# Transformer block with dilated attention, gated convolution and a feed-forward part

A Trainium2 kernel in Tile, and a series of changes to it. Each change is traced through the code, then its result is given.

The kernel normalizes and transposes the input into `hTh` and `hTl`, a float32r high part and remainder, and builds most float32 products from three float32r matmuls. Gated convolution inputs 2 to 7 and the convolution gates come from a seven-product block scheme run by `weave`; three groups of four attention heads follow, with the remaining convolutions between them, then the merge, the projections and the feed-forward part. TensorE accumulates in the PSUM tags `"pp"`, `"ps"`, `"pt"` and `"po"`, ScalarE and VectorE split and evacuate, and DMAs move weights and spill intermediates to DRAM. Long-lived operands share the 32 `"d"` slots, and split weights rotate through seven `"wh"` and `"wl"` slots fed by three `"wr"` slots. Tile derives all waits from tile accesses, and the pools `pre`, `att` and `mid` are opened one after another on the same space.

## The inputs

The reference program's inputs, by name, type and shape:

~~~text
x: float32 [1, 1024, 1024]
w_in: float32 [1, 1024, 8704]
b_gate: float32 [1, 2048]
rel_bias: float32 [32, 12]
w_attn_out: float32 [1, 512, 1024]
conv_dw_w: float32 [1, 31, 1024]
conv_dw_b: float32 [1, 1024]
conv_ln_g: float32 [1, 1024]
conv_ln_b: float32 [1, 1024]
conv_pw_w: float32 [1, 1024, 1024]
w_out: float32 [1, 1024, 1024]
norm_mix_pre: float32 [1, 1024]
norm_mix_post: float32 [1, 1024]
norm_ffn_pre: float32 [1, 1024]
norm_ffn_post: float32 [1, 1024]
w_up: float32 [1, 1024, 5632]
ffn_conv_w: float32 [1, 3, 5632]
ffn_conv_b: float32 [1, 5632]
w_down: float32 [1, 2816, 1024]
~~~

## The kernel

This version passes the check below. Parts that the changes do not touch are left out, as marked.

~~~python
import math
from contextlib import ExitStack
import numpy as np
import concourse.bass as bass
import concourse.tile as tile
from concourse import mybir
from concourse.masks import make_identity
from concourse._compat import with_exitstack
F32 = mybir.dt.float32
F32R = mybir.dt.float32r
I32 = mybir.dt.int32
AF = mybir.ActivationFunctionType
ALU = mybir.AluOpType
AX = mybir.AxisListType
P = 128
S = 1024
D = 1024
KC = D // P
NT = S // P
NH = 4
HD = 128
DFF = 2816
NF = DFF // P
TAPS = 31
RMS_EPS = 1e-6
LN_EPS = 1e-5
MASK = 1e30
LAG = 2000
QSCALE = HD ** -0.5
DILATION = (1, 4, 16)
BW = (384, 384, 256)
BOFF = (0, 384, 768)
BCOLS = 1024
def t5_bucket(dist):
    dist = np.asarray(dist)
    d = np.maximum(dist, 1).astype(np.float32)
    large = 16 + (np.log(d / np.float32(16)) / np.float32(math.log(2048 / 16)) * np.float32(16)).astype(np.int32)
    return np.where(dist < 16, dist, np.minimum(large, 31))
# ... lines 39 to 54 left out
def score_tiles(g):
    out = []
    for n in range(NT):
        first = n == 0 if g == 0 else n % 2 == 0 if g == 1 else True
        if first:
            out.append((n * P, P, P if g < 2 else 0))
        else:
            out.append(((n - 1) * P, 2 * P, 0))
    return out
@with_exitstack
def trunk_kernel(ctx: ExitStack, tc: tile.TileContext, a, out):
    nc = tc.nc
    PSUM = bass.MemoryType.PSUM
    const = ctx.enter_context(tc.tile_pool(name="const", bufs=1))
    wpool = ctx.enter_context(tc.tile_pool(name="wpool", bufs=1))
    dpool = ctx.enter_context(tc.tile_pool(name="dpool", bufs=32))
    psum = ctx.enter_context(tc.tile_pool(name="psum", bufs=1, space=PSUM))
    dram = ctx.enter_context(tc.tile_pool(name="dram", bufs=1, space=bass.MemoryType.DRAM))
    def pp_tile():
        return psum.tile([P, S], F32, tag="pp", name="pp", bufs=2)
    banks = [0]
    def ps_tile(shape=(P, 512), tag=None):
        if tag is None:
            tag = ("ps", "pt", "ps", "po")[banks[0] % 4]
            banks[0] += 1
        return psum.tile(list(shape), F32, tag=tag, name=tag, bufs=2 if tag == "ps" else 1)
    n_tiles = [0]
    def dt(dtype=F32, shape=(P, S)):
        n_tiles[0] += 1
        return dpool.tile(list(shape), dtype, tag="d", name=f"d{n_tiles[0]}", uniquify=True)
    def f(ap):
        return ap.bitcast(F32)
    ident = const.tile([P, P], F32, name="ident")
    make_identity(nc, ident)
    mix_g = const.tile([P, KC], F32, name="mix_g")
    ffn_g = const.tile([P, KC], F32, name="ffn_g")
    conv_w = const.tile([P, KC, TAPS], F32, name="conv_w")
    conv_b = const.tile([P, KC], F32, name="conv_b")
    gate_b = const.tile([P, 2 * KC], F32, name="gate_b")
    ffn_w = const.tile([P, 2 * NF, 3], F32, name="ffn_w")
    ffn_b = const.tile([P, 2 * NF], F32, name="ffn_b")
    def small_loads():
        nc.gpsimd.dma_start(ffn_g, a["ffn_g"])
        nc.gpsimd.dma_start(conv_w, a["conv_w"])
        nc.gpsimd.dma_start(conv_b, a["conv_b"])
        nc.gpsimd.dma_start(gate_b, a["gate_b"])
        nc.gpsimd.dma_start(ffn_w, a["ffn_w"])
        nc.gpsimd.dma_start(ffn_b, a["ffn_b"])
    def rsqrt_of(ss, scale, eps, pool, tag, n=1):
        h = pool.tile([P, n], F32, tag=f"{tag}h", name=f"{tag}h", bufs=2)
        y = pool.tile([P, n], F32, tag=f"{tag}y", name=f"{tag}y", bufs=2)
        t = pool.tile([P, n], F32, tag=f"{tag}t", name=f"{tag}t", bufs=2)
# ... lines 107 to 119 left out
    def transposed(rows, parts, gain, tag=None):
        n = len(rows)
        for k in range(KC):
            pt = ps_tile((P, n, P), tag)
            for t in range(n):
                nc.tensor.transpose(pt[:, t, :], rows[t][:, k * P:(k + 1) * P], ident)
            pt = pt.rearrange("p a b -> p (a b)")
            hi, lo = parts(k)
            nc.scalar.activation(hi, pt, AF.Copy, scale=gain[:, k:k + 1])
            nc.vector.scalar_tensor_tensor(lo, pt, gain[:, k:k + 1], f(hi), op0=ALU.mult, op1=ALU.subtract)
    def split(raw, shape, pool, tag, bufs):
        hi = pool.tile(list(shape), F32R, tag=f"{tag}h", name=f"{tag}h", bufs=bufs)
        lo = pool.tile(list(shape), F32R, tag=f"{tag}l", name=f"{tag}l", bufs=bufs)
        nc.scalar.copy(hi, raw)
        nc.vector.tensor_sub(lo, raw, f(hi))
        return hi, lo
    def load_pair(src, groups):
        res = []
        for g in range(groups):
            raw = wpool.tile([P, 2, 256], F32, tag="wr", name="wr", bufs=3)
            nc.sync.dma_start(raw, src[g])
            res.append(split(raw, (P, 2, 256), wpool, "w", 7))
        return res
    def load_v(g, k):
        raw = wpool.tile([P, NH * HD], F32, tag="wr", name="wr", bufs=3)
        nc.sync.dma_start(raw, a["w_v"][g, k])
        return split(raw, (P, NH * HD), wpool, "w", 7)
    def mm3(ps, lh, ll, rh, rl, first, last):
        nc.tensor.matmul(ps, lh, rh, start=first, stop=False)
        nc.tensor.matmul(ps, lh, rl, start=False, stop=False)
        nc.tensor.matmul(ps, ll, rh, start=False, stop=last)
    def project(w, c, x, ps, halves=(0, 1)):
        nk = 2 * len(w)
        cs = slice(c * P, c * P + P)
        for h in halves:
            for k in range(nk):
                wh, wl = w[k // 2]
                xh, xl = x(k, h)
                mm3(ps[:, h * 512:h * 512 + 512], wh[:, k % 2, cs], wl[:, k % 2, cs], xh, xl, k == 0, k == nk - 1)
    def wsplit(raw):
        return split(raw, (P, 512), wpool, "w", 7)
    WEIGHT = {"P1": "a11", "P2": "a12", "P3": "s4", "P4": "a22", "P5": "s1", "P6": "s2", "P7": "s3"}
    OPERAND = {"P1": "B11", "P2": "B21", "P3": "B22", "P4": "T4", "P5": "T1", "P6": "T2", "P7": "T3"}
    AT = {"P1": 2, "P5": 4, "P2": 7, "P6": 8, "P7": 10, "P3": 12, "P4": 13}
    RAWS = ("a11", "a12", "a21", "a22")
    AHEAD = 5
    LO, HI = slice(0, 512), slice(512, 1024)
    def product(ps, w, X, x, first, last, open_=False):
        for k in range(4):
            cs = slice(k * P, k * P + P)
            xh, xl = X[x, k]
            for n, (wp, xp) in enumerate(((w[0], xh), (w[0], xl), (w[1], xh))):
                nc.tensor.matmul(ps, wp[:, cs], xp, start=first and k == 0 and n == 0,
                                 stop=last and k == 3 and n == 2, skip_group_check=open_)
    class Seven:
        raws = {}
        def __init__(self, src, X, j):
            self.src, self.X, self.j = src, X, j
            self.t = {}
        def load(self, name, q):
            self.t[name] = self.raws[name]()
            nc.sync.dma_start(self.t[name], self.src[q])
        def sum_(self, name, op, a, b):
            self.t[name] = self.sum_tile()
            getattr(nc.gpsimd, op)(self.t[name], self.t[a], self.t[b])
        def split(self, p):
            self.t[p] = wsplit(self.t[WEIGHT[p]])
        def multiply(self, p):
            if p == "P1":
                self.b1, self.b2 = [ps_tile(tag=tag) for tag in (("ps", "ps"), ("pt", "po"))[self.n % 2]]
            b = self.b1 if p in ("P1", "P2", "P3") else self.b2
            product(b, self.t[p], self.X, OPERAND[p], p in ("P1", "P5"), False, True)
# ... lines 192 to 207 left out
        def steps(self):
            yield from ((AT[p], 0, lambda p=p: self.multiply(p)) for p in AT)
            yield from ((AT[p] - AHEAD, 2, lambda p=p: self.split(p)) for p in AT)
            yield from ((AT[p], 5, lambda p=p: self.take(p)) for p in AT)
            for at, name, q in ((-5, "a21", 2), (-5, "a22", 3), (-5, "a11", 0), (0, "a12", 1), (5, "a22", 3)):
                yield at, 1, lambda name=name, q=q: self.load(name, q)
            for at, *args in ((-3, "s1", "tensor_add", "a21", "a22"), (-2, "s3", "tensor_sub", "a11", "a21"),
                              (-1, "s2", "tensor_sub", "s1", "a11"), (3, "s4", "tensor_sub", "a12", "s2")):
                yield at, 3, lambda args=args: self.sum_(*args)
            for at, what in self.after():
                yield at, 4, what
    def weave(pairs, sum_tile, extra=()):
        todo = list((at, rank, -1, what) for at, rank, what in extra)
        for n, pair in enumerate(pairs):
            pair.n, pair.sum_tile = n, sum_tile
            todo += [(7 * n + at, rank, n, what) for at, rank, what in pair.steps()]
        with tc.manual_schedule():
            for *_, what in sorted(todo, key=lambda x: x[:3]):
                what()
    with ExitStack() as mix:
        hTh, hTl = [], []
        def full(xh, xl):
            return lambda k, h: (xh[k][:, h * 512:h * 512 + 512], xl[k][:, h * 512:h * 512 + 512])
        h_in = full(hTh, hTl)
        convn = dram.tile([S, D], F32, name="convn")
        oscr = dram.tile([S, 3, NH, HD], F32, name="oscr")
        mscr = dram.tile([S, 3, NH, 2], F32, name="mscr")
        sigc = dram.tile([KC, P, S], F32, name="sigc")
        vscr = dram.tile([12, BCOLS], F32, name="vscr")
        bscr = dram.tile([12, P, BW[0]], F32, name="bscr")
        cinscr = dram.tile([KC, P, S], F32, name="cinscr")
        def conv_taps(m, cin, acc):
            yield lambda: nc.vector.tensor_scalar(acc, cin[:, 0:S], conv_w[:, m, 0:1], conv_b[:, m:m + 1],
                                                  op0=ALU.mult, op1=ALU.add)
            for k in range(1, TAPS):
                yield lambda k=k: nc.vector.scalar_tensor_tensor(acc, cin[:, k:k + S], conv_w[:, m, k:k + 1], acc,
                                                                 op0=ALU.mult, op1=ALU.add)
        def conv_half(nat, acc, q, tag=None):
            pt = ps_tile((P, 4, P), "pt") if tag is None else pp_tile()[:, 0:512].rearrange("p (a b) -> p a b", b=P)
            for k in range(4):
                nc.tensor.transpose(pt[:, k, :], acc[:, (4 * q + k) * P:(4 * q + k + 1) * P], ident)
            nc.scalar.copy(nat[:, q * 512:(q + 1) * 512], pt.rearrange("p a b -> p (a b)"))
        def conv_store(m, nat):
            nc.gpsimd.dma_start(
                convn.rearrange("(n p) (m c) -> p n m c", p=P, c=P)[:, :, m, :],
                nat[:, 0:S].rearrange("p (n c) -> p n c", c=P))
        with tc.tile_pool(name="pre", bufs=1) as pre:
            def raw_tile():
                return pre.tile([P, 512], F32, tag="wq", name="wq", bufs=2)
            def early_tile():
                return wpool.tile([P, 512], F32, tag="wr", name="wr", bufs=3)
            def u_tile():
                return pre.tile([P, S], F32, tag="u", name="u", bufs=4)
            def cin_tile():
                return pre.tile([P, TAPS - 1 + S], F32, tag="cin", name="cin", bufs=2)
            xt = [dt() for _ in range(NT)]
            for i in range(4):
                nc.sync.dma_start(xt[i], a["x"][i * P:(i + 1) * P, :])
            nc.scalar.dma_start(mix_g, a["mix_g"])
            early = [early_tile()]
            nc.gpsimd.tensor_copy(early[0][0:1, 0:1], xt[3][0:1, 0:1])
            for i in range(4, 8):
                nc.gpsimd.dma_start(xt[i], a["x"][i * P:(i + 1) * P, :])
            small_loads()
            hTh += [dt(F32R) for _ in range(KC)]
            hTl += [dt(F32R) for _ in range(KC)]
            def norm_rows(T0, n):
                rows = xt[T0:T0 + n]
                ss = pre.tile([P, 4], F32, tag="ss", name="ss", bufs=2)
                for t in range(n):
                    sq = dt()
                    nc.scalar.activation(sq, rows[t], AF.Square, accum_out=ss[:, t:t + 1])
                r = rsqrt_of(ss[:, :n], 1.0 / D, RMS_EPS, pre, f"rx{n}", n)
                for t in range(n):
                    if n == 4 and t >= 2:
                        nc.scalar.mul(rows[t], rows[t], r[:, t:t + 1])
                    else:
                        nc.vector.tensor_scalar(rows[t], rows[t], r[:, t:t + 1], None, op0=ALU.mult)
                return rows
            for T0, n in ((0, 2), (2, 2)):
                ts = slice(T0 * P, (T0 + n) * P)
                transposed(norm_rows(T0, n), lambda k: (hTh[k][:, ts], hTl[k][:, ts]), mix_g)
            X = {}
            for k in range(KC):
                for b, h in (("B11", LO), ("B12", HI)) if k < 4 else (("B21", LO), ("B22", HI)):
                    X[b, k % 4] = (hTh[k][:, h], hTl[k][:, h])
            cins = [cin_tile() for _ in range(2)]
            kept = {}
            def glu_plain(h):
                for j in range(2):
                    if j == 0:
                        both = pp_tile()
                        pss = [both[:, LO], both[:, HI]]
                    else:
                        pss = [ps_tile(tag=tag) for tag in (("ps", "ps"), ("pt", "po"))[h]]
                    for c, ps in enumerate(pss):
                        for kh in range(2):
                            key = j, 2 * c + kh
                            if h == 0 or key not in kept:
                                raw = early.pop() if early else early_tile()
                                nc.sync.dma_start(raw, a["w_glu"][key])
                                w = wsplit(raw)
                                if len(kept) < 6:
                                    kept[key] = w
                            else:
                                w = kept[key]
                            product(ps, w, X, ("B11", "B21", "B12", "B22")[2 * h + kh], kh == 0, kh == 1)
                    cs = slice(TAPS - 1 + h * 512, TAPS - 1 + (h + 1) * 512)
                    nc.scalar.activation(cins[j][:, cs], pss[0], AF.Sigmoid)
                    nc.vector.tensor_mul(cins[j][:, cs], pss[1], cins[j][:, cs])
            for cin in cins:
                nc.gpsimd.memset(cin[:, 0:TAPS - 1], 0.0)
            glu_plain(0)
            rows = norm_rows(4, 4)
            def parts(x, hi, lo):
                nc.scalar.copy(hi, x)
                nc.vector.tensor_sub(lo, x, f(hi))
            wide = [u_tile() for _ in range(4)]
            for k in range(4):
                for n, tag in enumerate(("pt", "po")):
                    pt = ps_tile((P, 4, P), tag)
                    c = k + 4 * n
                    for t in range(4):
                        nc.tensor.transpose(pt[:, t, :], rows[t][:, c * P:c * P + P], ident)
                    x = wide[k][:, n * 512:(n + 1) * 512]
                    nc.scalar.activation(x, pt.rearrange("p a b -> p (a b)"), AF.Copy, scale=mix_g[:, c:c + 1])
                    parts(x, hTh[c][:, HI], hTl[c][:, HI])
            def operand(name, k, x):
                t = dt(F32R, (P, 2, 512))
                parts(x, t[:, 0], t[:, 1])
                X[name, k] = (t[:, 0], t[:, 1])
            b12 = [w[:, LO] for w in wide]
            b22 = [w[:, HI] for w in wide]
            sums = [dt() for _ in range(2)]
            sums = [sums[k // 2][:, (LO, HI)[k % 2]] for k in range(4)]
            for k in range(4):
                nc.vector.tensor_sub(sums[k], b12[k], f(X["B11", k][0]))
                nc.vector.tensor_sub(sums[k], sums[k], f(X["B11", k][1]))
                operand("T1", k, sums[k])
            for k in range(4):
                nc.vector.tensor_sub(sums[k], b22[k], sums[k])
                operand("T2", k, sums[k])
            for k in range(4):
                nc.gpsimd.tensor_sub(b12[k], b22[k], b12[k])
                operand("T3", k, b12[k])
            for k in range(4):
                nc.vector.tensor_sub(b22[k], f(X["B21", k][0]), sums[k])
                nc.vector.tensor_add(b22[k], b22[k], f(X["B21", k][1]))
                operand("T4", k, b22[k])
            glu_plain(1)
            class Mix(Seven):
                raws = {"a11": raw_tile, "a12": raw_tile, "a21": early_tile, "a22": early_tile}
                out_tile = staticmethod(u_tile)
            class Glu(Mix):
                def after(self):
                    g = lambda: self.gate
                    return ((13, lambda: nc.scalar.activation(g(), g(), AF.Sigmoid)),
                            (14, lambda: nc.vector.tensor_mul(g(), g(), self.val)),
                            (15, lambda: nc.gpsimd.dma_start(cinscr[self.j], g())))
            class Gates(Mix):
                def open_(self, x, m):
                    nc.scalar.activation(x, x, AF.Sigmoid, bias=gate_b[:, KC + m:KC + m + 1])
                def after(self):
                    m = 2 * self.j
                    return ((13, lambda: self.open_(self.gate, m)),
                            (14, lambda: nc.gpsimd.dma_start(sigc[m], self.gate)),
                            (14, lambda: self.open_(self.val, m + 1)),
                            (15, lambda: nc.gpsimd.dma_start(sigc[m + 1], self.val)))
            extra = []
            acc = [None]
            def conv_start():
                acc[0] = pre.tile([P, S], F32, tag="acc", name="acc", bufs=1)
# ... lines 380 to 387 left out
            weave([Glu(a["w_glu"][m], X, m) for m in range(2, KC)] + [Gates(a["w_gc"][m], X, m) for m in range(4)],
                  lambda: pre.tile([P, 512], F32, tag="ws", name="ws", bufs=4), extra)
        with tc.tile_pool(name="att", bufs=1) as att:
            relb = att.tile([33, 12], F32, name="relb")
            sel = att.tile([33, BCOLS], F32, tag="cin", name="sel", bufs=2)
            vrow = att.tile([12, BCOLS], F32, tag="cin", name="vrow", bufs=2)
# ... lines 394 to 396 left out
            for h in range(2):
                pv = ps_tile()
                nc.tensor.matmul(pv[:12, :], relb, sel[:, h * 512:(h + 1) * 512], start=True, stop=True)
                nc.vector.tensor_copy(vrow[:, h * 512:(h + 1) * 512], pv[:12, :])
            nc.gpsimd.dma_start(vscr, vrow)
            for g in range(3):
                nc.gpsimd.dma_start(
                    bscr[4 * g:4 * g + 4, :, :BW[g]],
                    vscr[4 * g:4 * g + 4, BOFF[g]:BOFF[g] + BW[g]].unsqueeze(1).to_broadcast((4, P, BW[g])))
            ready = []
            def conv(m):
                cin = att.tile([P, TAPS - 1 + S], F32, tag="cin", name="cin", bufs=2)
                acc = att.tile([P, S], F32, tag="acc", name="acc", bufs=2)
                nc.gpsimd.memset(cin[:, 0:TAPS - 1], 0.0)
                nc.gpsimd.dma_start(cin[:, TAPS - 1:], cinscr[m])
                with tc.high_priority(offset=-LAG):
                    for tap in conv_taps(m, cin, acc):
                        tap()
                ready.append((m, cin, acc))
            def conv_out():
                m, nat, acc = ready.pop(0)
                for q in range(2):
                    conv_half(nat, acc, q)
                conv_store(m, nat)
            def perm(ap, g):
                if g == 0:
                    return ap
                r = 4 if g == 1 else 8
                return ap.rearrange("p (i r) -> p r i", r=r)
            def blocks(ap, g):
                if g == 0:
                    return ap
                r = 4 if g == 1 else 8
                return ap.rearrange("p (r i) -> p r i", r=r)
            def values_of(g):
                vt = [dt(F32R, (P, NH, 2, HD)) for _ in range(NT)]
                st = 1 if g == 0 else 4 if g == 1 else 8
                for half in range(2):
                    pv = [pp_tile() for _ in range(2)]
                    for k in range(KC):
                        wh, wl = load_v(g, k)
                        for t4 in range(4):
                            T = half * 4 + t4
                            o = T * P if g == 0 else (T % 2) * 512 + T // 2 if g == 1 else T
                            ps = pv[t4 // 2][:, (t4 % 2) * 512:(t4 % 2) * 512 + 512]
                            sl = slice(o, o + (P - 1) * st + 1, st)
                            nc.tensor.matmul(ps, hTh[k][:, sl], wh, start=k == 0, stop=False)
                            nc.tensor.matmul(ps, hTh[k][:, sl], wl, start=False, stop=False)
                            nc.tensor.matmul(ps, hTl[k][:, sl], wh, start=False, stop=k == KC - 1)
                    for t4 in range(4):
                        src = pv[t4 // 2][:, (t4 % 2) * 512:(t4 % 2) * 512 + 512].rearrange("p (j c) -> p j c", c=HD)
                        dst = vt[half * 4 + t4]
                        tag = ("sn", "pe", "th", "tl")[t4]
                        raw = att.tile([P, 2, 256], F32, tag=tag, name=tag, bufs=2)
                        raw = raw.rearrange("p a (b c) -> p (a b) c", c=HD)
                        nc.scalar.copy(raw, src)
                        nc.scalar.copy(dst[:, :, 0, :], raw)
                        nc.vector.tensor_sub(dst[:, :, 1, :], raw, f(dst[:, :, 0, :]))
                return vt
            def head(g, j, vt, n_out):
                bt = att.tile([P, 256], F32, tag="bias", name="bias", bufs=2)
                bw = 256 if g < 2 else 128
                nc.gpsimd.dma_start(
                    bt[:, 0:bw],
                    bass.AP(tensor=bscr.tensor, offset=bscr[4 * g + j, 0, P - 1].offset,
                            ap=[[BW[0] - 1, P], [1, bw]]))
                w = load_pair(a["w_qk"][g * NH + j], 4)
                pq, pk = pp_tile(), pp_tile()
                qh, ql, kh, kl = (dt(F32R) for _ in range(4))
                project(w, 0, h_in, pq)
                nc.scalar.activation(blocks(qh, g), perm(pq, g), AF.Copy, scale=-QSCALE)
                nc.vector.scalar_tensor_tensor(blocks(ql, g), perm(pq, g), -QSCALE, blocks(f(qh), g),
                                               op0=ALU.mult, op1=ALU.subtract)
                project(w, 1, h_in, pk)
                nc.scalar.copy(blocks(kh, g), perm(pk, g))
                nc.vector.tensor_sub(blocks(kl, g), perm(pk, g), blocks(f(kh), g))
                for _ in range(n_out):
                    conv_out()
                core(g, j, bt, (qh, ql, kh, kl), vt)
            def core(g, j, bt, qk, vt):
                tiles = score_tiles(g)
                steps = list(range(0, NT, 2))
                ost = att.tile([P, NT, HD], F32, tag="ost", name="ost", bufs=2)
                ml = att.tile([P, NT, 2], F32, tag="ml", name="ml", bufs=2)
                def scores(T2):
                    qh, ql, kh, kl = qk
                    ps = ps_tile((P, 2, 256), "ps")
                    for t in range(2):
                        k0, nk, b0 = tiles[T2 + t]
                        qs = slice((T2 + t) * P, (T2 + t + 1) * P)
                        ks = slice(k0, k0 + nk)
                        mm3(ps[:, t, :nk], qh[:, qs], ql[:, qs], kh[:, ks], kl[:, ks], True, True)
                    return ps
                def softmax(T2, ps):
                    sn = att.tile([P, 2, 256], F32, tag="sn", name="sn", bufs=2)
                    pe = att.tile([P, 2, 256], F32, tag="pe", name="pe", bufs=2)
                    for t in range(2):
                        k0, nk, b0 = tiles[T2 + t]
                        nc.vector.tensor_tensor_reduce(
                            out=sn[:, t, :nk], in0=ps[:, t, :nk], in1=bt[:, b0:b0 + nk], scale=1.0,
                            scalar=3e38, op0=ALU.add, op1=ALU.min, accum_out=ml[:, T2 + t, 0:1])
                        nc.scalar.activation(pe[:, t, :nk], sn[:, t, :nk], AF.Exp, bias=ml[:, T2 + t, 0:1],
                                             scale=-1.0, accum_out=ml[:, T2 + t, 1:2])
                    return pe
                def values(T2, pe):
                    idx = [(t, b) for t in range(2) for b in range(tiles[T2 + t][1] // P)]
                    n = len(idx)
                    pt = ps_tile((P, 4, P), "pt")
                    for i, (t, b) in enumerate(idx):
                        nc.tensor.transpose(pt[:, i, :], pe[:, t, b * P:(b + 1) * P], ident)
                    th = att.tile([P, 4, P], F32R, tag="th", name="th", bufs=2)
                    tl = att.tile([P, 4, P], F32R, tag="tl", name="tl", bufs=2)
                    nc.scalar.copy(th[:, :n, :], pt[:, :n, :])
                    nc.vector.tensor_sub(tl[:, :n, :], pt[:, :n, :], f(th[:, :n, :]))
                    po = ps_tile((P, 2, 2 * HD), "po")
                    for i, (t, b) in enumerate(idx):
                        kb = tiles[T2 + t][0] // P + b
                        vk = vt[kb][:, j]
                        last = b == tiles[T2 + t][1] // P - 1
                        nc.tensor.matmul(po[:, t, :], th[:, i, :], vk.rearrange("p a c -> p (a c)"),
                                         start=b == 0, stop=False)
                        nc.tensor.matmul(po[:, t, 0:HD], tl[:, i, :], vk[:, 0, :], start=False, stop=last)
                    o = ost[:, T2:T2 + 2, :]
                    nc.scalar.copy(o, po[:, :, 0:HD])
                    nc.vector.tensor_add(o, po[:, :, HD:], o)
                    if T2 == NT - 2:
                        spill()
                def spill():
                    for scr, src in ((oscr, ost), (mscr, ml)):
                        if g == 0:
                            dst = scr.rearrange("(n q) g j e -> q n g j e", q=P)[:, :, g, j, :]
                            nc.gpsimd.dma_start(dst, src)
                        elif g == 1:
                            dst = scr.rearrange("(n q r) g j e -> q r n g j e", n=2, r=4)
                            for r in range(4):
                                nc.gpsimd.dma_start(dst[:, r, :, g, j, :], src[:, 2 * r:2 * r + 2, :])
                        else:
                            dst = scr.rearrange("(q b) g j e -> q b g j e", b=8)[:, :, g, j, :]
                            nc.gpsimd.dma_start(dst, src)
                ps = [scores(st) for st in steps[:2]]
                pe = softmax(steps[0], ps[0])
                for i, st in enumerate(steps):
                    if i + 2 < len(steps):
                        ps.append(scores(steps[i + 2]))
                    nxt = softmax(steps[i + 1], ps[i + 1]) if i + 1 < len(steps) else None
                    values(st, pe)
                    pe = nxt
            convs = {(0, 1): [2], (0, 3): [3], (1, 1): [4], (1, 3): [5], (2, 0): [6], (2, 2): [7]}
            for g in range(3):
                vt = values_of(g)
                for j in range(NH):
                    head(g, j, vt, len(ready) if (g, j) in ((0, 3), (1, 1), (1, 3), (2, 0), (2, 2)) else 0)
                    for m in convs.get((g, j), ()):
                        conv(m)
            ga = {}
            def gates(mp):
                w = load_pair(a["w_gate"][mp], 4)
                for c in range(2):
                    m = 2 * mp + c
                    pg = pp_tile()
                    project(w, c, h_in, pg)
                    ga[m] = dt()
                    nc.scalar.activation(ga[m], pg, AF.Sigmoid, bias=gate_b[:, m:m + 1])
            while ready:
                conv_out()
            mls = att.tile([P, NT, 3, NH, 2], F32, tag="bias", name="mls", bufs=2)
            beta = const.tile([P, NT, 3, NH], F32, name="beta")
            wsum = att.tile([P, NT, NH], F32, name="wsum")
            def weights():
                nc.gpsimd.dma_start(mls, mscr.rearrange("(n q) g j e -> q n g j e", q=P))
                nm, l = mls[:, :, :, :, 0], mls[:, :, :, :, 1]
                nc.vector.tensor_tensor(wsum, nm[:, :, 0], nm[:, :, 1], op=ALU.min)
                nc.vector.tensor_tensor(wsum, wsum, nm[:, :, 2], op=ALU.min)
                for g in range(3):
                    nc.vector.tensor_sub(beta[:, :, g], wsum, nm[:, :, g])
                nc.scalar.activation(beta, beta, AF.Exp)
                for g in range(3):
                    nc.vector.tensor_mul(l[:, :, g], l[:, :, g], beta[:, :, g])
                nc.vector.tensor_add(wsum, l[:, :, 0], l[:, :, 1])
                nc.vector.tensor_add(wsum, wsum, l[:, :, 2])
                nc.vector.reciprocal(wsum, wsum)
                for g in range(3):
                    nc.vector.tensor_mul(beta[:, :, g], beta[:, :, g], wsum)
            weights()
            for mp in range(2):
                gates(mp)
        with tc.tile_pool(name="mid", bufs=1) as mid:
            ln_g = mid.tile([P, KC], F32, name="ln_g")
            ln_b = mid.tile([P, KC], F32, name="ln_b")
            nc.scalar.dma_start(ln_g, a["ln_g"])
            nc.scalar.dma_start(ln_b, a["ln_b"])
            def nat_tile():
                return mid.tile([P, S], F32, tag="nat", name="nat", bufs=5)
            aTh, aTl = [], []
            def merge(n):
                if not aTh:
                    aTh.extend(dt(F32R) for _ in range(NH))
                    aTl.extend(dt(F32R) for _ in range(NH))
                ld = mid.tile([P, 3, NH, HD], F32, tag="ld", name="ld", bufs=3)
                nc.sync.dma_start(ld, oscr[n * P:(n + 1) * P])
                for g in range(3):
                    nc.vector.tensor_mul(ld[:, g], ld[:, g], beta[:, n, g].unsqueeze(2).to_broadcast((P, NH, HD)))
                nc.vector.tensor_add(ld[:, 0], ld[:, 0], ld[:, 1])
                nc.vector.tensor_add(ld[:, 0], ld[:, 0], ld[:, 2])
                pt = ps_tile((P, 4, P))
                for j in range(NH):
                    nc.tensor.transpose(pt[:, j, :], ld[:, 0, j, :], ident)
                cs = slice(n * P, (n + 1) * P)
                for j in range(NH):
                    nc.scalar.copy(aTh[j][:, cs], pt[:, j, :])
                    nc.vector.tensor_sub(aTl[j][:, cs], pt[:, j, :], f(aTh[j][:, cs]))
            for n in range(NT):
                if n % 4 == 0:
                    gates(2 + n // 4)
                merge(n)
            cT = {}
            def norm_half(h):
                nat = []
                for t in range(4 * h, 4 * h + 4):
                    x = nat_tile()
                    nc.sync.dma_start(x, convn[t * P:(t + 1) * P, :])
                    st = mid.tile([P, 2, 6], F32, tag="st", name="st", bufs=2)
                    mv = mid.tile([P, 2], F32, tag="mv", name="mv", bufs=2)
                    for q in range(2):
                        nc.vector.bn_stats(st[:, q, :], x[:, q * 512:(q + 1) * 512])
                    nc.vector.bn_aggr(mv, st)
                    r = rsqrt_of(mv[:, 1:2], 1.0, LN_EPS, mid, "ln")
                    nc.vector.tensor_scalar(x, x, mv[:, 0:1], r, op0=ALU.subtract, op1=ALU.mult)
                    nat.append(x)
                for k in range(KC):
                    pt = ps_tile((P, 4, P))
                    for t in range(4):
                        nc.tensor.transpose(pt[:, t, :], nat[t][:, k * P:(k + 1) * P], ident)
                    s = mid.tile([P, 512], F32, tag="s", name="s", bufs=2)
                    nc.scalar.activation(s, pt.rearrange("p a b -> p (a b)"), AF.Silu,
                                         scale=ln_g[:, k:k + 1], bias=ln_b[:, k:k + 1])
                    cT[k, h] = dt(F32R, (P, 2, 512))
                    nc.scalar.copy(cT[k, h][:, 0], s)
                    nc.vector.tensor_sub(cT[k, h][:, 1], s, f(cT[k, h][:, 0]))
            def y_a(mp):
                w = load_pair(a["w_attn_out"][mp], 2)
                for c in range(2):
                    py = pp_tile()
                    project(w, c, full(aTh, aTl), py)
                    nc.vector.tensor_mul(ga[2 * mp + c], py, ga[2 * mp + c])
            y_a(0)
            norm_half(0)
# ... lines 644 to 647 left out
            mT = {}
            for mp in range(4):
                w = load_pair(a["conv_pw"][mp], 4)
                for c in range(2):
                    m = 2 * mp + c
                    gc = nat_tile()
                    nc.sync.dma_start(gc, sigc[m])
                    py = pp_tile()
# ... lines 656 to 663 left out
        x2s = dram.tile([S, D], F32, name="x2s")
        h2T, X = {}, {}
        tok = ctx.enter_context(tc.tile_pool(name="tok", bufs=1))
        def u_tile():
            return tok.tile([P, S], F32, tag="u", name="u", bufs=6)
        with tc.tile_pool(name="res", bufs=1) as res:
            post = res.tile([P, D], F32, name="post")
            nc.scalar.dma_start(post, a["norm_mix_post"].to_broadcast((P, D)))
            wo = {}
            for q in range(2):
                for k in range(KC):
                    raw = wpool.tile([P, 512], F32, tag="wr", name="wr", bufs=3)
# ... lines 676 to 683 left out
            def nat2(tag, bufs):
                return res.tile([P, D], F32, tag=tag, name=tag, bufs=bufs)
            for h in range(2):
                h2 = []
                for t in range(4):
                    T = 4 * h + t
# ... lines 690 to 698 left out
                    ss = res.tile([P, 4], F32, tag="ss", name="ss", bufs=2)
# ... lines 700 to 722 left out
        def parts(x):
            t = dt(F32R, (P, 2, 512))
            nc.scalar.copy(t[:, 0], x)
            nc.vector.tensor_sub(t[:, 1], x, f(t[:, 0]))
            return t[:, 0], t[:, 1]
# ... lines 728 to 758 left out
    with tc.tile_pool(name="ffn", bufs=1) as ffn:
        fscr = dram.tile([NF, P, S], F32, name="fscr")
        uscr = dram.tile([2, 2, P, S], F32, name="uscr")
        def scaled(src, c):
            o = u_tile()
            nc.scalar.activation(o, src, AF.Identity, scale=ffn_w[:, c, 2:3], bias=ffn_b[:, c:c + 1])
            return o
        def taps(o, src, c):
            for k in (1, 0):
                d = 2 - k
                nc.vector.scalar_tensor_tensor(o[:, d:], src[:, :S - d], ffn_w[:, c, k:k + 1], o[:, d:],
                                               op0=ALU.mult, op1=ALU.add)
        def raw_tile(early=False):
            if early:
                return wpool.tile([P, 512], F32, tag="wr", name="wr", bufs=3)
            return ffn.tile([P, 512], F32, tag="wq", name="wq", bufs=5)
        def quadrant(j, q):
            raw = raw_tile(True)
            nc.sync.dma_start(raw, a["w_up"][j, q])
            return raw
# ... lines 779 to 803 left out
        def plain_out(j):
            o = []
            for c in range(2):
                u = u_tile()
                nc.gpsimd.dma_start(u, uscr[j, c])
                o.append(scaled(u, c * NF + j))
                taps(o[c], u, c * NF + j)
            nc.scalar.activation(o[0], o[0], AF.Gelu_apprx_tanh)
            nc.vector.tensor_mul(o[0], o[0], o[1])
            nc.gpsimd.dma_start(fscr[j], o[0])
        class Up(Seven):
            raws = {name: (lambda: ffn.tile([P, 512], F32, tag="wq", name="wq", bufs=5)) for name in RAWS}
            out_tile = staticmethod(u_tile)
            def __init__(self, j):
                super().__init__(a["w_up"][j], X, j)
            def scale_gate(self):
                self.og = scaled(self.gate, self.j)
            def scale_val(self):
                self.ov = scaled(self.val, NF + self.j)
            def taps_gate(self):
                taps(self.og, self.gate, self.j)
            def gelu(self):
                nc.scalar.activation(self.og, self.og, AF.Gelu_apprx_tanh)
            def taps_val(self):
                taps(self.ov, self.val, NF + self.j)
            def join(self):
                nc.vector.tensor_mul(self.og, self.og, self.ov)
            def store(self):
                nc.gpsimd.dma_start(fscr[self.j], self.og)
            def after(self):
                return ((13, self.scale_gate), (14, self.taps_gate), (14, self.scale_val), (15, self.gelu),
                        (15, self.taps_val), (16, self.join), (17, self.store))
        up_plain((0, 1))
        weave([Up(n + 2) for n in range(NF - 2)], lambda: ffn.tile([P, 512], F32, tag="ws", name="ws", bufs=4))
# ... lines 838 to 840 left out
        def finish(T, banks):
# ... lines 842 to 846 left out
            ss = ffn.tile([P, 2], F32, tag="ss", name="ss", bufs=2)
            for q, cs in enumerate(cols):
                sq = ffn.tile([P, 512], F32, tag="ws", name="sq", bufs=4)
# ... lines 850 to 871 left out
            def step(t, k, ft, w):
                ts = slice(t * P, (t + 1) * P)
                for q in range(2):
                    mm3(banks[t][q], ft[:, 0, ts], ft[:, 1, ts], *w[q], k == 2, k == 1)
# ... lines 876 to 889 left out
def _pairs(w, cols):
    K, N = w.shape
    blk = w.reshape(K // 256, 2, P, N // P, P)
    out = []
    for c0, c1 in cols:
        out.append(np.stack([blk[:, :, :, c0], blk[:, :, :, c1]], axis=3).transpose(0, 2, 1, 3, 4))
    return np.ascontiguousarray(np.stack(out).reshape(len(cols), K // 256, P, 2, 256))
def _quads(w, cols):
    blk = w.reshape(2, 4, P, w.shape[1] // P, P)
    out = [blk[:, :, :, c].transpose(0, 2, 1, 3).reshape(2, P, 512) for pair in cols for c in pair]
    return np.ascontiguousarray(np.stack(out).reshape(len(cols), 4, P, 512))
_OUT = ((1, S, D), "float32")
# ... lines 902 to 904 left out
    def vec(v):
        return np.ascontiguousarray(v.reshape(-1, P).T)
# ... lines 907 to 928 left out
def kernel(**inputs):
# ... lines 930 to 933 left out
    for name, v in _layout({k: np.asarray(v) for k, v in inputs.items()}).items():
        v = np.ascontiguousarray(v)
        arrays[f"in_{name}_dram"] = v
        a[name] = nc.dram_tensor(f"in_{name}_dram", v.shape, mybir.dt.from_np(v.dtype), kind="ExternalInput").ap()
    out = nc.dram_tensor("out_0_dram", _OUT[0], mybir.dt.from_np(np.dtype(_OUT[1])), kind="ExternalOutput").ap()
# ... lines 939 to 943 left out
~~~

## The check

Each version is built for the chip and then run in the instruction-level simulator with its race detector on. The run must end, and the outputs must be finite and agree with the reference within bounds. A version can fail by a data race (a PSUM bank conflict among them), a semaphore race, a deadlock, NaN or inf, wrong values, a read of memory that it has not written, or a refusal by the build. The simulator fills memory that was never written with NaN and refuses most reads of bytes that still belong to an earlier tile. Tile gives a tile its slot at its first write; tiles of one tag take their slots in the order in which the code first writes them, while other ready work may be reordered; a deadlock over slots is found when the kernel is built.

## Change 1, to the kernel above

~~~diff
--- before.py
+++ after.py
@@ -264,10 +264,6 @@
             for i in range(4):
                 nc.sync.dma_start(xt[i], a["x"][i * P:(i + 1) * P, :])
             nc.scalar.dma_start(mix_g, a["mix_g"])
-            early = [early_tile()]
-            nc.gpsimd.tensor_copy(early[0][0:1, 0:1], xt[3][0:1, 0:1])
-            for i in range(4, 8):
-                nc.gpsimd.dma_start(xt[i], a["x"][i * P:(i + 1) * P, :])
             small_loads()
             hTh += [dt(F32R) for _ in range(KC)]
             hTl += [dt(F32R) for _ in range(KC)]
@@ -284,7 +280,7 @@
                     else:
                         nc.vector.tensor_scalar(rows[t], rows[t], r[:, t:t + 1], None, op0=ALU.mult)
                 return rows
-            for T0, n in ((0, 2), (2, 2)):
+            for T0, n in ((0, 1), (1, 3)):
                 ts = slice(T0 * P, (T0 + n) * P)
                 transposed(norm_rows(T0, n), lambda k: (hTh[k][:, ts], hTl[k][:, ts]), mix_g)
             X = {}
@@ -304,7 +300,7 @@
                         for kh in range(2):
                             key = j, 2 * c + kh
                             if h == 0 or key not in kept:
-                                raw = early.pop() if early else early_tile()
+                                raw = early_tile()
                                 nc.sync.dma_start(raw, a["w_glu"][key])
                                 w = wsplit(raw)
                                 if len(kept) < 6:
@@ -318,6 +314,8 @@
             for cin in cins:
                 nc.gpsimd.memset(cin[:, 0:TAPS - 1], 0.0)
             glu_plain(0)
+            for i in range(4, 8):
+                nc.sync.dma_start(xt[i], a["x"][i * P:(i + 1) * P, :])
             rows = norm_rows(4, 4)
             def parts(x, hi, lo):
                 nc.scalar.copy(hi, x)
@@ -446,12 +444,8 @@
                     for t4 in range(4):
                         src = pv[t4 // 2][:, (t4 % 2) * 512:(t4 % 2) * 512 + 512].rearrange("p (j c) -> p j c", c=HD)
                         dst = vt[half * 4 + t4]
-                        tag = ("sn", "pe", "th", "tl")[t4]
-                        raw = att.tile([P, 2, 256], F32, tag=tag, name=tag, bufs=2)
-                        raw = raw.rearrange("p a (b c) -> p (a b) c", c=HD)
-                        nc.scalar.copy(raw, src)
-                        nc.scalar.copy(dst[:, :, 0, :], raw)
-                        nc.vector.tensor_sub(dst[:, :, 1, :], raw, f(dst[:, :, 0, :]))
+                        nc.scalar.copy(dst[:, :, 0, :], src)
+                        nc.vector.tensor_sub(dst[:, :, 1, :], src, f(dst[:, :, 0, :]))
                 return vt
             def head(g, j, vt, n_out):
                 bt = att.tile([P, 256], F32, tag="bias", name="bias", bufs=2)
@@ -541,7 +535,7 @@
                     nxt = softmax(steps[i + 1], ps[i + 1]) if i + 1 < len(steps) else None
                     values(st, pe)
                     pe = nxt
-            convs = {(0, 1): [2], (0, 3): [3], (1, 1): [4], (1, 3): [5], (2, 0): [6], (2, 2): [7]}
+            convs = {(0, 0): [2], (0, 2): [3], (1, 0): [4], (1, 2): [5], (2, 0): [6], (2, 2): [7]}
             for g in range(3):
                 vt = values_of(g)
                 for j in range(NH):
@@ -557,11 +551,20 @@
                     project(w, c, h_in, pg)
                     ga[m] = dt()
                     nc.scalar.activation(ga[m], pg, AF.Sigmoid, bias=gate_b[:, m:m + 1])
+            for mp in range(2):
+                gates(mp)
             while ready:
                 conv_out()
-            mls = att.tile([P, NT, 3, NH, 2], F32, tag="bias", name="mls", bufs=2)
-            beta = const.tile([P, NT, 3, NH], F32, name="beta")
-            wsum = att.tile([P, NT, NH], F32, name="wsum")
+        with tc.tile_pool(name="mid", bufs=1) as mid:
+            ln_g = mid.tile([P, KC], F32, name="ln_g")
+            ln_b = mid.tile([P, KC], F32, name="ln_b")
+            nc.scalar.dma_start(ln_g, a["ln_g"])
+            nc.scalar.dma_start(ln_b, a["ln_b"])
+            def nat_tile():
+                return mid.tile([P, S], F32, tag="nat", name="nat", bufs=5)
+            mls = mid.tile([P, NT, 3, NH, 2], F32, name="mls")
+            beta = mid.tile([P, NT, 3, NH], F32, name="beta")
+            wsum = mid.tile([P, NT, NH], F32, name="wsum")
             def weights():
                 nc.gpsimd.dma_start(mls, mscr.rearrange("(n q) g j e -> q n g j e", q=P))
                 nm, l = mls[:, :, :, :, 0], mls[:, :, :, :, 1]
@@ -577,22 +580,12 @@
                 nc.vector.reciprocal(wsum, wsum)
                 for g in range(3):
                     nc.vector.tensor_mul(beta[:, :, g], beta[:, :, g], wsum)
-            weights()
-            for mp in range(2):
-                gates(mp)
-        with tc.tile_pool(name="mid", bufs=1) as mid:
-            ln_g = mid.tile([P, KC], F32, name="ln_g")
-            ln_b = mid.tile([P, KC], F32, name="ln_b")
-            nc.scalar.dma_start(ln_g, a["ln_g"])
-            nc.scalar.dma_start(ln_b, a["ln_b"])
-            def nat_tile():
-                return mid.tile([P, S], F32, tag="nat", name="nat", bufs=5)
             aTh, aTl = [], []
             def merge(n):
                 if not aTh:
                     aTh.extend(dt(F32R) for _ in range(NH))
                     aTl.extend(dt(F32R) for _ in range(NH))
-                ld = mid.tile([P, 3, NH, HD], F32, tag="ld", name="ld", bufs=3)
+                ld = mid.tile([P, 3, NH, HD], F32, tag="ld", name="ld", bufs=2)
                 nc.sync.dma_start(ld, oscr[n * P:(n + 1) * P])
                 for g in range(3):
                     nc.vector.tensor_mul(ld[:, g], ld[:, g], beta[:, n, g].unsqueeze(2).to_broadcast((P, NH, HD)))
@@ -605,6 +598,7 @@
                 for j in range(NH):
                     nc.scalar.copy(aTh[j][:, cs], pt[:, j, :])
                     nc.vector.tensor_sub(aTl[j][:, cs], pt[:, j, :], f(aTh[j][:, cs]))
+            weights()
             for n in range(NT):
                 if n % 4 == 0:
                     gates(2 + n // 4)
~~~

This change delays the loads of `xt[4:8]`, regroups the first norms, drops the staging tile in `values_of`, starts four convolutions one head earlier, and moves `mls`, `beta`, `wsum` and `weights` into `mid`. Two things are to be checked: whether two entries in `ready` fit the two `cin` and two `acc` slots, and whether `xt[4:8]`, first written after `glu_plain(0)`, find free `"d"` slots.

In `conv`, an entry of `ready` keeps one `"acc"` tile and one `"cin"` tile, which `conv_out` reuses as `nat`, until `conv_store`. `conv(2)` follows head (0, 0) and `conv(3)` follows (0, 2), so head (0, 3) takes `len(ready)` as 2 and empties the list. Convolution 4 leaves at (1, 1), 5 at (1, 3), 6 at (2, 2), and 7 in `while ready:`. The first two `"cin"` tiles, `sel` and `vrow`, are last read by the `pv` matmuls and the DMA to `vscr`, which need no convolution. At most two entries stand against `bufs=2`.

The `"d"` tiles first written up to `norm_rows(4, 4)` are 8 of `xt`, 16 of `hTh` and `hTl`, and 1 + 3 + 4 `sq` tiles. That is 32 against `bufs=32`, so each finds a slot even if none has been released. The loads of `xt[4:8]` stand in front of `norm_rows(4, 4)`, and its `AF.Square` reads wait for them. `weights()`, now in `mid`, still precedes every `merge` that reads `beta`.

Verdict: it passes the check.

Result: the version passed the check.

## Change 2, to the kernel above

~~~diff
--- before.py
+++ after.py
@@ -446,9 +446,7 @@
                     for t4 in range(4):
                         src = pv[t4 // 2][:, (t4 % 2) * 512:(t4 % 2) * 512 + 512].rearrange("p (j c) -> p j c", c=HD)
                         dst = vt[half * 4 + t4]
-                        tag = ("sn", "pe", "th", "tl")[t4]
-                        raw = att.tile([P, 2, 256], F32, tag=tag, name=tag, bufs=2)
-                        raw = raw.rearrange("p a (b c) -> p (a b) c", c=HD)
+                        raw = f(dst[:, :, 1, :])
                         nc.scalar.copy(raw, src)
                         nc.scalar.copy(dst[:, :, 0, :], raw)
                         nc.vector.tensor_sub(dst[:, :, 1, :], raw, f(dst[:, :, 0, :]))
@@ -560,7 +558,7 @@
             while ready:
                 conv_out()
             mls = att.tile([P, NT, 3, NH, 2], F32, tag="bias", name="mls", bufs=2)
-            beta = const.tile([P, NT, 3, NH], F32, name="beta")
+            beta = att.tile([P, NT, 3, NH], F32, name="beta")
             wsum = att.tile([P, NT, NH], F32, name="wsum")
             def weights():
                 nc.gpsimd.dma_start(mls, mscr.rearrange("(n q) g j e -> q n g j e", q=P))
@@ -592,7 +590,7 @@
                 if not aTh:
                     aTh.extend(dt(F32R) for _ in range(NH))
                     aTl.extend(dt(F32R) for _ in range(NH))
-                ld = mid.tile([P, 3, NH, HD], F32, tag="ld", name="ld", bufs=3)
+                ld = mid.tile([P, 3, NH, HD], F32, tag="ld", name="ld", bufs=2)
                 nc.sync.dma_start(ld, oscr[n * P:(n + 1) * P])
                 for g in range(3):
                     nc.vector.tensor_mul(ld[:, g], ld[:, g], beta[:, n, g].unsqueeze(2).to_broadcast((P, NH, HD)))
~~~

This change stages each value block in the low half of `dst` instead of a separate `raw` tile, allocates `beta` from `att`, and gives `ld` two slots. Two things are to be checked: whether the subtraction that reads and writes `dst[:, :, 1, :]` in place leaves the correct remainder, and whether `beta` keeps its bytes until the last `merge` has read it.

The first copy fills `raw`, the float32 view of `dst[:, :, 1, :]`; the second rounds it into `dst[:, :, 0, :]`; the subtraction writes each remainder where it read `raw`. The numbers are right.

`beta` is last read in `merge(7)`, after `att` has closed. `dpool` and `wpool` take 165,888 bytes per partition of the 208 KiB usable by the Trainium skill's SBUF page, leaving 47,104. `att` needs over 43,000, and `nat`, `ld` and `s` of `mid` 36,864, so `mid` lies on `att`'s bytes and waits for `beta`. But `beta` is released only by multiplications into `ld`, a `mid` tile.

No `merge` writes `aTh`, so `y_a(0)` keeps two of seven `"wh"` slots. Weights loaded behind it fill the other five and the three `"wr"` slots; the next split waits forever.

Verdict: it deadlocks.

Result: the version deadlocked.

~~~text
DeadlockException: Deadlock detected!
Tile wh_7826 (needed by I-7828, InstTensorCopy from kernel.py::133) is waiting for a slot of tag 'wh' (without tag= or offset=, a tile's tag is its name) of pool 'wpool' (bufs=7); all of that tag's slots are held by wh_7300, wh_7306, wh_7528, wh_7534, wh_7756, wh_7762, wh_7820.
Tile wr_7894 (needed by I-7895, InstDMACopy from kernel.py::140) is waiting for a slot of tag 'wr' (without tag= or offset=, a tile's tag is its name) of pool 'wpool' (bufs=3); all of that tag's slots are held by wr_7824, wr_7882, wr_7888.
If the tiles on a line above must be live at the same time, raise bufs= for their tag or give some of them another tag.
  line 937, in kernel: with tile.TileContext(nc, schedule_with_timeline_sim=True) as tc:
~~~

## Change 3, on top of change 1

~~~diff
--- before.py
+++ after.py
@@ -303,7 +303,7 @@
                                 raw = early_tile()
                                 nc.sync.dma_start(raw, a["w_glu"][key])
                                 w = wsplit(raw)
-                                if len(kept) < 6:
+                                if len(kept) < 7:
                                     kept[key] = w
                             else:
                                 w = kept[key]
@@ -322,8 +322,8 @@
                 nc.vector.tensor_sub(lo, x, f(hi))
             wide = [u_tile() for _ in range(4)]
             for k in range(4):
-                for n, tag in enumerate(("pt", "po")):
-                    pt = ps_tile((P, 4, P), tag)
+                for n in range(2):
+                    pt = ps_tile((P, 4, P))
                     c = k + 4 * n
                     for t in range(4):
                         nc.tensor.transpose(pt[:, t, :], rows[t][:, c * P:c * P + P], ident)
@@ -539,7 +539,7 @@
             for g in range(3):
                 vt = values_of(g)
                 for j in range(NH):
-                    head(g, j, vt, len(ready) if (g, j) in ((0, 3), (1, 1), (1, 3), (2, 0), (2, 2)) else 0)
+                    head(g, j, vt, j % 2 if (g, j) != (2, 3) else 0)
                     for m in convs.get((g, j), ()):
                         conv(m)
             ga = {}
~~~

This change keeps up to seven split weights in `kept`, takes the banks for the `wide` transposes from the `ps_tile` rotation, and sets `n_out` by head parity. Two things are to be checked: whether the eighth weight of `glu_plain(0)` can get its `"w"` slots while `kept` holds seven pairs, and whether the transposes' `"ps"` banks are released by `glu_plain(0)` in time.

`kept` takes keys (0, 0) to (1, 2), so the split of key (1, 3) is an eighth pair against `bufs=7`. The pair of (0, 0) is last read in `glu_plain(1)`, by `product` with `B12`, the `HI` columns of `hTh[0:4]` and `hTl[0:4]`. Those come from `xt[4:8]` through `norm_rows(4, 4)` and the `wide` transposes, none of which reads key (1, 3). Its raw load, ahead of the `xt` loads on the sync queue, needs one of three `"wr"` slots only, and `both` has a second `"pp"` slot. Tile may run this ready work ahead of the waiting split, which then gets the slots of (0, 0).

With `j == 1`, `glu_plain(0)` takes both `"ps"` banks. The bank of keys (1, 0) and (1, 1) is released by its `AF.Sigmoid`; the other stays open for (1, 3). The eight `wide` tiles use four `"ps"`, two `"pt"` and two `"po"`, each released by the activation that reads it, so one `"ps"` bank serves all four.

Each odd head except (2, 3) pops the single entry that the even head before it left.

Verdict: it passes the check.

Result: the version passed the check.

## Change 4, to the kernel above

~~~diff
--- before.py
+++ after.py
@@ -446,12 +446,8 @@
                     for t4 in range(4):
                         src = pv[t4 // 2][:, (t4 % 2) * 512:(t4 % 2) * 512 + 512].rearrange("p (j c) -> p j c", c=HD)
                         dst = vt[half * 4 + t4]
-                        tag = ("sn", "pe", "th", "tl")[t4]
-                        raw = att.tile([P, 2, 256], F32, tag=tag, name=tag, bufs=2)
-                        raw = raw.rearrange("p a (b c) -> p (a b) c", c=HD)
-                        nc.scalar.copy(raw, src)
-                        nc.scalar.copy(dst[:, :, 0, :], raw)
-                        nc.vector.tensor_sub(dst[:, :, 1, :], raw, f(dst[:, :, 0, :]))
+                        nc.scalar.copy(dst[:, :, 0, :], src)
+                        nc.vector.tensor_sub(dst[:, :, 1, :], src, f(dst[:, :, 0, :]))
                 return vt
             def head(g, j, vt, n_out):
                 bt = att.tile([P, 256], F32, tag="bias", name="bias", bufs=2)
@@ -541,7 +537,7 @@
                     nxt = softmax(steps[i + 1], ps[i + 1]) if i + 1 < len(steps) else None
                     values(st, pe)
                     pe = nxt
-            convs = {(0, 1): [2], (0, 3): [3], (1, 1): [4], (1, 3): [5], (2, 0): [6], (2, 2): [7]}
+            convs = {(0, 0): [2], (0, 2): [3], (1, 0): [4], (1, 2): [5], (2, 0): [6], (2, 2): [7]}
             for g in range(3):
                 vt = values_of(g)
                 for j in range(NH):
~~~

This change makes `values_of` split each value block straight from PSUM without the `raw` tile, and starts convolutions 2 to 5 one head earlier. Two things are to be checked: whether both reads of `src` finish before its `"pp"` bank is written again, and whether the `cin` and `acc` slots suffice for the convolutions waiting in `ready` until `conv_out` takes them.

In `values_of`, `src` is one 512-column bank of a `"pp"` tile, completed by the matmul with `stop=k == KC - 1`. `nc.scalar.copy(dst[:, :, 0, :], src)` reads it, and `nc.vector.tensor_sub` then reads `src` and the high half, which lies in SBUF. That is one PSUM input, the limit the Trainium skill's PSUM page gives a VectorE instruction. The next tile in this slot is another `pp_tile()`, first written by a matmul. Tile releases a tile only after all its accesses, so that matmul waits for both reads.

An entry of `ready` holds one `"cin"` and one `"acc"` tile until `conv_store`. `conv(2)` after head (0, 0) and `conv(3)` after (0, 2) make two entries, and head (0, 3) takes both, since `len(ready)` is 2 there. Convolution 4 enters after (1, 0) and leaves at (1, 1); 5 enters after (1, 2) and leaves at (1, 3). At (2, 0) the list is empty; 6 enters after it and leaves at (2, 2), and 7 leaves in `while ready:`. Two entries at most stand against two slots of each tag.

Verdict: it passes the check.

Result: the version passed the check.

## Change 5, on top of change 1

~~~diff
--- before.py
+++ after.py
@@ -539,7 +539,7 @@
             for g in range(3):
                 vt = values_of(g)
                 for j in range(NH):
-                    head(g, j, vt, len(ready) if (g, j) in ((0, 3), (1, 1), (1, 3), (2, 0), (2, 2)) else 0)
+                    head(g, j, vt, j % 2 if (g, j) != (2, 3) else 0)
                     for m in convs.get((g, j), ()):
                         conv(m)
             ga = {}
@@ -580,6 +580,16 @@
                 nc.vector.reciprocal(wsum, wsum)
                 for g in range(3):
                     nc.vector.tensor_mul(beta[:, :, g], beta[:, :, g], wsum)
+            weights()
+            for mp in range(2):
+                gates(mp)
+        with tc.tile_pool(name="mid", bufs=1) as mid:
+            ln_g = mid.tile([P, KC], F32, name="ln_g")
+            ln_b = mid.tile([P, KC], F32, name="ln_b")
+            nc.scalar.dma_start(ln_g, a["ln_g"])
+            nc.scalar.dma_start(ln_b, a["ln_b"])
+            def nat_tile():
+                return mid.tile([P, S], F32, tag="nat", name="nat", bufs=5)
             aTh, aTl = [], []
             def merge(n):
                 if not aTh:
~~~

This change sets `n_out` by head parity, and adds a `weights()` call, two `gates` calls and a second opening of `mid` before `merge`, leaving the existing ones in place. Two things are to be checked: whether `mls`, `wsum` and `beta` own their bytes wherever `weights` and `merge` use them, and whether the repeated `gates` calls find `"d"` slots for `ga`.

`mls`, `beta` and `wsum` are tiles of the first `mid`. The added `with tc.tile_pool(name="mid", bufs=1) as mid:` closes that pool and opens a second one on the space given back. Yet the later `weights()` call writes all three tiles again, and every `merge` multiplies by `beta[:, n, g]`. Tile cannot release `beta` before the read in `merge(7)`, and the second pool's tiles wait for that release. `ld` is one of them, and the multiplication that would release `beta` reads and writes `ld`.

The first four `ga` tiles have no reader once `gates` is repeated, so they go back after their write. Then 16 of `hTh` and `hTl`, 8 of `ga`, and 8 of `aTh` and `aTl` make 32 against 32 `"d"` slots.

The circle is therefore at `beta`. No `merge` writes `aTh` or `aTl`, so `y_a(0)` cannot multiply and keeps two of seven `"wh"` slots. Weights loaded behind it fill the other five, unsplit ones hold all three `"wr"` slots, and the next split waits for a slot that nothing returns.

Verdict: it deadlocks.

Result: the version deadlocked.

~~~text
DeadlockException: Deadlock detected!
Tile wh_8074 (needed by I-8076, InstTensorCopy from kernel.py::133) is waiting for a slot of tag 'wh' (without tag= or offset=, a tile's tag is its name) of pool 'wpool' (bufs=7); all of that tag's slots are held by wh_7548, wh_7554, wh_7776, wh_7782, wh_8004, wh_8010, wh_8068.
Tile wr_8142 (needed by I-8143, InstDMACopy from kernel.py::140) is waiting for a slot of tag 'wr' (without tag= or offset=, a tile's tag is its name) of pool 'wpool' (bufs=3); all of that tag's slots are held by wr_8072, wr_8130, wr_8136.
If the tiles on a line above must be live at the same time, raise bufs= for their tag or give some of them another tag.
  line 943, in kernel: with tile.TileContext(nc, schedule_with_timeline_sim=True) as tc:
~~~

## Change 6, on top of change 1

~~~diff
--- before.py
+++ after.py
@@ -349,9 +349,9 @@
                 nc.gpsimd.tensor_sub(b12[k], b22[k], b12[k])
                 operand("T3", k, b12[k])
             for k in range(4):
-                nc.vector.tensor_sub(b22[k], f(X["B21", k][0]), sums[k])
-                nc.vector.tensor_add(b22[k], b22[k], f(X["B21", k][1]))
-                operand("T4", k, b22[k])
+                nc.vector.tensor_sub(sums[k], f(X["B21", k][0]), sums[k])
+                nc.vector.tensor_add(sums[k], sums[k], f(X["B21", k][1]))
+                operand("T4", k, sums[k])
             glu_plain(1)
             class Mix(Seven):
                 raws = {"a11": raw_tile, "a12": raw_tile, "a21": early_tile, "a22": early_tile}
@@ -539,7 +539,7 @@
             for g in range(3):
                 vt = values_of(g)
                 for j in range(NH):
-                    head(g, j, vt, len(ready) if (g, j) in ((0, 3), (1, 1), (1, 3), (2, 0), (2, 2)) else 0)
+                    head(g, j, vt, j % 2 if (g, j) != (2, 3) else 0)
                     for m in convs.get((g, j), ()):
                         conv(m)
             ga = {}
~~~

This change computes the `T4` operand in `sums` instead of `b22`, and sets `n_out` by head parity. Two things are to be checked: whether the `T2` split of each `sums[k]` has finished reading before `T4` overwrites it, and whether every `T4` operand tile can get a `"d"` slot given how long the tiles behind `sums` stay in use.

`operand("T2", k, sums[k])` reads `sums[k]` with `nc.scalar.copy` and `nc.vector.tensor_sub` in `parts`. The `T4` line `nc.vector.tensor_sub(sums[k], f(X["B21", k][0]), sums[k])` writes the same bytes afterwards in the code, so Tile holds it for both reads. The values of `T2` and `T4` are right.

The `"d"` slots number 32. `hTh` and `hTl` hold 16, and attention code such as `values_of` still reads them. `T1`, `T2` and `T3` hold 12, read by every pair in `weave`. `sums` holds two tiles, with `sums[0]` and `sums[1]` in the first. That makes 30; `T4` for `k` of 0 and 1 makes 32. The first `sums` tile then goes, and `k == 2` takes its slot: 16 + 15 + 1 = 32.

For `k == 3`, `parts` needs a new `"d"` tile for its output while its input `x` is `sums[3]`. The second `sums` tile is released only after that `parts` has read it, and `parts` cannot write before a slot is free. The other 31 tiles wait for `weave`, whose `"P4"` multiplies by this very operand under `tc.manual_schedule()`. No slot returns.

Verdict: it deadlocks.

Result: the version deadlocked.

~~~text
DeadlockException: Deadlock detected!
Tile d50_576 (needed by I-577, InstTensorCopy from kernel.py::321) is waiting for a slot of tag 'd' of pool 'dpool' (bufs=32); all of that tag's slots are held by d10_111, d11_112, d12_113, d13_114, d14_115, d15_116, d16_117, d17_118, d18_119, d19_120, d20_121, d21_122, d22_123, d23_124, d24_125, d34_506, d35_509, d36_514, d37_519, d38_524, d39_528, d40_532, d41_536, d42_540, d43_544, d44_548, d45_552, d46_556, d47_561, d48_566, d49_571, d9_110.
Tile wr_1057 (needed by I-1058, InstDMACopy from kernel.py::181) is waiting for a slot of tag 'wr' (without tag= or offset=, a tile's tag is its name) of pool 'wpool' (bufs=3); all of that tag's slots are held by wr_906, wr_991, wr_993.
If the tiles on a line above must be live at the same time, raise bufs= for their tag or give some of them another tag.
[cut]
~~~

## Change 7, to the kernel above

~~~diff
--- before.py
+++ after.py
@@ -560,7 +560,7 @@
             while ready:
                 conv_out()
             mls = att.tile([P, NT, 3, NH, 2], F32, tag="bias", name="mls", bufs=2)
-            beta = const.tile([P, NT, 3, NH], F32, name="beta")
+            beta = att.tile([P, NT, 3, NH], F32, name="beta")
             wsum = att.tile([P, NT, NH], F32, name="wsum")
             def weights():
                 nc.gpsimd.dma_start(mls, mscr.rearrange("(n q) g j e -> q n g j e", q=P))
~~~

This change allocates `beta` from the `att` pool instead of `const`. Two things are to be checked: whether `att` has room for `beta` beside its other tiles when `weights` first writes it, and whether the bytes of `beta` remain its own through every read of it in `merge`.

`beta` is 8 × 3 × 4 float32, 384 bytes per partition. `dpool` takes 32 × 4,096 bytes and `wpool` 34,816, which leaves 47,104 of the 208 KiB that the Trainium skill's SBUF page calls usable. `const` takes about 2,400 of these and the other `att` tiles about 43,600, so `beta` fits beside them.

The last reads of `beta` lie in `merge`, under `mid`, after `att` has closed. `nat`, `ld` and `s` alone take 20,480 + 18,432 + 4,096 bytes, so `mid` has to lie on `att`'s bytes and can start only when `att`'s tiles are released. `beta` is released after `merge(7)` has multiplied `ld[:, g]` by it. `ld` is a `mid` tile, so its load waits for `beta`, and `beta` waits for `ld`.

No `merge` writes `aTh` or `aTl`. `y_a(0)` has split its two weight pairs and cannot multiply, so two of seven `"wh"` slots stay held. The weights behind it fill the other five, unsplit ones hold the three `"wr"` slots, and the next split and the next load wait with nothing left to run.

Verdict: it deadlocks.

Result: the version deadlocked.

~~~text
DeadlockException: Deadlock detected!
Tile wh_7850 (needed by I-7852, InstTensorCopy from kernel.py::133) is waiting for a slot of tag 'wh' (without tag= or offset=, a tile's tag is its name) of pool 'wpool' (bufs=7); all of that tag's slots are held by wh_7324, wh_7330, wh_7552, wh_7558, wh_7780, wh_7786, wh_7844.
Tile wr_7918 (needed by I-7919, InstDMACopy from kernel.py::140) is waiting for a slot of tag 'wr' (without tag= or offset=, a tile's tag is its name) of pool 'wpool' (bufs=3); all of that tag's slots are held by wr_7848, wr_7906, wr_7912.
If the tiles on a line above must be live at the same time, raise bufs= for their tag or give some of them another tag.
  line 939, in kernel: with tile.TileContext(nc, schedule_with_timeline_sim=True) as tc:
~~~

## Change 8, on top of change 1

~~~diff
--- before.py
+++ after.py
@@ -264,6 +264,10 @@
             for i in range(4):
                 nc.sync.dma_start(xt[i], a["x"][i * P:(i + 1) * P, :])
             nc.scalar.dma_start(mix_g, a["mix_g"])
+            early = [early_tile()]
+            nc.gpsimd.tensor_copy(early[0][0:1, 0:1], xt[3][0:1, 0:1])
+            for i in range(4, 8):
+                nc.gpsimd.dma_start(xt[i], a["x"][i * P:(i + 1) * P, :])
             small_loads()
             hTh += [dt(F32R) for _ in range(KC)]
             hTl += [dt(F32R) for _ in range(KC)]
@@ -539,7 +543,7 @@
             for g in range(3):
                 vt = values_of(g)
                 for j in range(NH):
-                    head(g, j, vt, len(ready) if (g, j) in ((0, 3), (1, 1), (1, 3), (2, 0), (2, 2)) else 0)
+                    head(g, j, vt, j % 2 if (g, j) != (2, 3) else 0)
                     for m in convs.get((g, j), ()):
                         conv(m)
             ga = {}
~~~

This change restores the `early` tile and the early GpSimd loads of `xt[4:8]`, keeps the later loads of the same tiles, and sets `n_out` by head parity. Two things are to be checked: whether the second load of `xt[4:8]` is ordered before `norm_rows(4, 4)` changes those rows, and whether the `"wr"` slot of `early`, never popped, is released for later weights.

`xt[4:8]` are first written by the GpSimd DMAs and written again by `nc.sync.dma_start(xt[i], a["x"][i * P:(i + 1) * P, :])` after `glu_plain(0)`. The queues differ, but both write the same tiles, so Tile makes the second load wait for the first. `norm_rows(4, 4)` comes later in the code: its `AF.Square` reads and its in-place multiplications wait for the second load. Both loads bring the same rows, and no new `"d"` tile arises: 8 of `xt`, 16 of `hTh` and `hTl`, and 8 `sq` make 32 for 32 slots.

`early[0]` is accessed once, by `nc.gpsimd.tensor_copy(early[0][0:1, 0:1], xt[3][0:1, 0:1])`, which needs only the load of `xt[3]`. With no reader, its `"wr"` slot goes back after that copy.

Convolutions 2 to 7 enter `ready` after heads (0, 0), (0, 2), (1, 0), (1, 2), (2, 0) and (2, 2). Each odd head up to (2, 1) pops one, head (2, 3) pops none, and `while ready:` takes the last.

Verdict: it passes the check.

Result: the version passed the check.

## Change 9, on top of change 1

~~~diff
--- before.py
+++ after.py
@@ -280,7 +280,7 @@
                     else:
                         nc.vector.tensor_scalar(rows[t], rows[t], r[:, t:t + 1], None, op0=ALU.mult)
                 return rows
-            for T0, n in ((0, 1), (1, 3)):
+            for T0, n in ((0, 2), (2, 2)):
                 ts = slice(T0 * P, (T0 + n) * P)
                 transposed(norm_rows(T0, n), lambda k: (hTh[k][:, ts], hTl[k][:, ts]), mix_g)
             X = {}
@@ -539,7 +539,7 @@
             for g in range(3):
                 vt = values_of(g)
                 for j in range(NH):
-                    head(g, j, vt, len(ready) if (g, j) in ((0, 3), (1, 1), (1, 3), (2, 0), (2, 2)) else 0)
+                    head(g, j, vt, j % 2 if (g, j) != (2, 3) else 0)
                     for m in convs.get((g, j), ()):
                         conv(m)
             ga = {}
~~~

This change normalizes and transposes the first four row tiles as two groups of two instead of one and three, and sets `n_out` by head parity. Two things are to be checked: whether the two groups write all of the `LO` columns of `hTh` and `hTl`, and whether `ready` holds an entry at each `conv_out` call made from `head`.

The loop runs with `T0` of 0 and 2 and `n` of 2, so `ts` is columns 0 to 255, then 256 to 511. In each pass `transposed` goes over all eight `k`, puts two transposes into one bank, and writes `hTh[k][:, ts]` by the activation and `hTl[k][:, ts]` by the subtraction. The lambda reads `ts` inside the same pass. Together the passes fill `LO`, columns 0 to 511, which `B11` and `B21` name, and the matmuls of `glu_plain(0)` wait for both writers. The `sq` tiles number 2 + 2 + 4, so 8 of `xt`, 16 of `hTh` and `hTl` and 8 of `sq` are 32 tiles for 32 `"d"` slots.

`convs` appends after heads (0, 0), (0, 2), (1, 0), (1, 2), (2, 0) and (2, 2). `n_out` is 1 at (0, 1), (0, 3), (1, 1), (1, 3) and (2, 1), each right after one append, so every `ready.pop(0)` finds exactly one entry. Head (2, 3) takes none, and convolution 7 leaves in `while ready:`. One `"cin"` and one `"acc"` tile wait at a time, against two slots each.

Verdict: it passes the check.

Result: the version passed the check.
